# A change to a kernel

A Trainium2 kernel in Tile for eight cores. Each change is traced through the code before it is run; then its result is given, and at the end why.

## The inputs

From the reference program:

~~~python
D_MODEL = 1024
BATCH = 1
SEQ = 1024
DEPTH = 1
ATTN_WIDTH = D_MODEL // 2
ATTN_HEAD_DIM = 64
N_ATTN_HEADS = ATTN_WIDTH // ATTN_HEAD_DIM
MLSTM_WIDTH = D_MODEL - ATTN_WIDTH
N_MLSTM_HEADS = 4
MLSTM_HEAD_DIM = MLSTM_WIDTH // N_MLSTM_HEADS
MLSTM_CHUNK = 64
CONV_WIDTH = 4
DILATED_PATTERNS = ((128, 1), (512, 4), (2048, 16))
ATTN_BLOCK = 128
ATTN_SCALE = ATTN_HEAD_DIM ** -0.5
D_FF = ((8 * D_MODEL // 3 + 255) // 256) * 256
N_MOD = 6
RMS_EPS = 1e-6
IN_SPLITS = (ATTN_WIDTH, ATTN_WIDTH, ATTN_WIDTH,
             MLSTM_WIDTH, MLSTM_WIDTH, MLSTM_WIDTH,
             MLSTM_WIDTH,
             N_MLSTM_HEADS, N_MLSTM_HEADS)
IN_COLS = sum(IN_SPLITS)
kernel_name = "hymba_dilated_attn_mlstm_adaln_block"
_drawn_inputs = setup_float32
def setup_float32(seed: int = 0) -> dict:
    key = jax.random.key(0)
    ks = jax.random.split(key, 20)
    f32 = jnp.float32
    D = D_MODEL
    def nrm(k, shape, scale):
        return jax.random.normal(k, shape, f32) * scale
    b_ada = nrm(ks[15], (DEPTH, N_MOD * D), 0.02)
    gate_cols = jnp.zeros((N_MOD, D), f32).at[2].set(1.0).at[5].set(1.0).reshape(-1)
    b_ada = b_ada + gate_cols
    f_bias = jnp.linspace(3.0, 6.0, N_MLSTM_HEADS, dtype=f32)[None, :]
    return {
        "x": nrm(ks[0], (BATCH, SEQ, D), 1.0),
        "c": nrm(ks[1], (BATCH, D), 1.0),
        "g_mix": 1.0 + nrm(ks[2], (DEPTH, D), 0.02),
        "w_in": nrm(ks[3], (DEPTH, D, IN_COLS), D ** -0.5),
        "w_conv": nrm(ks[4], (DEPTH, CONV_WIDTH, 2 * MLSTM_WIDTH), CONV_WIDTH ** -0.5),
        "b_conv": nrm(ks[5], (DEPTH, 2 * MLSTM_WIDTH), 0.02),
        "b_igate": nrm(ks[6], (DEPTH, N_MLSTM_HEADS), 0.1),
        "b_fgate": f_bias + nrm(ks[7], (DEPTH, N_MLSTM_HEADS), 0.1),
        "q_norm_g": 1.0 + nrm(ks[8], (DEPTH, ATTN_HEAD_DIM), 0.02),
        "k_norm_g": 1.0 + nrm(ks[9], (DEPTH, ATTN_HEAD_DIM), 0.02),
        "mlstm_norm_g": 1.0 + nrm(ks[10], (DEPTH, MLSTM_WIDTH), 0.02),
        "w_out": nrm(ks[11], (DEPTH, D, D), D ** -0.5),
        "g_ffn": 1.0 + nrm(ks[12], (DEPTH, D), 0.02),
        "w_gate": nrm(ks[13], (DEPTH, D, D_FF), D ** -0.5),
        "w_up": nrm(ks[14], (DEPTH, D, D_FF), D ** -0.5),
        "w_down": nrm(ks[16], (DEPTH, D_FF, D), D_FF ** -0.5),
        "w_ada": nrm(ks[17], (DEPTH, D, N_MOD * D), 0.1 * D ** -0.5),
        "b_ada": b_ada,
    }
def setup_float32(seed=0):
    import zlib
    import numpy as np
    out = dict(_drawn_inputs(seed))
    spreads = {}
    factors = {'g_mix': 4.175,
     'b_conv': 55.541,
     'b_igate': 200.0,
     'q_norm_g': 8.0,
     'k_norm_g': 8.0,
     'mlstm_norm_g': 18.813,
     'g_ffn': 4.129}
    for name, (base, spread) in spreads.items():
        noise = np.random.default_rng([zlib.crc32(name.encode()), seed]).standard_normal(out[name].shape)
        drawn = base * np.exp(spread * noise) if base else spread * noise
        out[name] = __import__('jax').numpy.asarray(drawn.astype(out[name].dtype))
    for name, factor in factors.items():
        out[name] = (out[name] * factor).astype(out[name].dtype)
    return out
def setup_inputs():
    return {k: jnp.asarray(v).astype(jnp.bfloat16) for k, v in setup_float32(0).items()}
~~~

## The kernel

This version passes the check below.

~~~python
import math
import numpy as np
import ml_dtypes
from concourse import mybir, bass
from concourse.libnrt import PhysicalAddress, get_dma_mask_from_physical
from concourse.replica_groups import logical_to_physical_core_id
A8 = ("core_a", "core_b", "hbm")
RG = [list(range(8))]
BF = mybir.dt.bfloat16
F16 = mybir.dt.float16
F32 = mybir.dt.float32
ACT = mybir.ActivationFunctionType
ALU = mybir.AluOpType
AX = mybir.AxisListType
EPS = 1e-6
NEG = -1e30
def input_shard_spec():
    return {
        "w_ada": (None, A8, None),
        "c": (None, A8),
        "w_gate": (None, None, ("core_a", "core_b")),
        "w_up": (None, None, ("core_a", "core_b")),
    }
def _mult(rel):
    m = ((rel >= 0) & (rel <= 128)).astype(np.float64)
    m += (rel >= 0) & (rel <= 512) & (rel % 4 == 0)
    m += (rel >= 0) & (rel % 16 == 0)
    return m
def _constants():
    k = np.arange(128)[:, None]
    u = np.arange(1024)[None, :]
    m = _mult(u - k)
    with np.errstate(divide="ignore"):
        key_major = np.where(m > 0, np.log(m), NEG)
    query_major = np.where(_mult(k - (u - 896)) > 0, 0.0, NEG)
    ident = np.eye(128)
    cbf = np.concatenate([ident, key_major, query_major], axis=1).astype(ml_dtypes.bfloat16)
    j = np.arange(128)[None, :]
    tri = (k <= j).astype(np.float32)
    cf = np.concatenate([ident.astype(np.float32), tri], axis=1).astype(np.float32)
    late = np.where(k > j, -NEG, 0.0).astype(np.float32)
    zero, full = np.zeros((128, 128), np.float32), np.full((128, 128), -NEG, np.float32)
    mask2 = np.stack([np.concatenate([late, full], 1), np.concatenate([zero, late], 1)]).astype(np.float32)
    sel = (np.arange(8)[None, :, None] == 2 * np.arange(4)[None, None, :] + np.arange(2)[:, None, None]).astype(np.float32)
    return cbf, cf, mask2, sel
def kernel(tc, ins, outs):
    nc = tc.nc
    out = outs[0]
    cbf_np, cf_np, mask2_np, sel_np = _constants()
    cbf_d = nc.inline_tensor(cbf_np, name="cbf")
    cf_d = nc.inline_tensor(cf_np, name="cf")
    mask2_d = nc.inline_tensor(mask2_np, name="mask2")
    sel_d = nc.inline_tensor(sel_np, name="sel")
    pid = nc.partition_id()
    half = pid % 2
    head = pid // 2
    w_in = ins["w_in"][0].rearrange("(k p) c -> p k c", p=128)
    x = ins["x"][0]
    ENG = mybir.EngineType
    with (
        tc.sbuf_pool(name="w", bufs=1) as W,
        tc.sbuf_pool(name="s", bufs=1) as S,
        tc.sbuf_pool(name="t2", bufs=2) as T2,
        tc.psum_pool(name="ps", bufs=2) as PS,
        tc.manual_schedule(engines={ENG.PE, ENG.Activation, ENG.DVE, ENG.Pool}),
    ):
        def ps_one(name, shape=(128, 512), dt=F32):
            return PS.tile(list(shape), dt, name=name, tag="one", bufs=8)
        def after(load, anchor):
            tc.add_manual_dep(load.ins, anchor.ins.name, mybir.DependencyInfo(mybir.DependencyClass.Sync, mybir.DependencyReason.DATA), reason="hold back prefetch")
        c_t = S.tile([128, 1], BF, name="c_t")
        wada = W.tile([128, 6144], BF, name="wada", tag="wada")
        nc.sync.dma_start(out=wada[:, 0:2048], in_=ins["w_ada"][0][:, 0:2048])
        nc.sync.dma_start(out=c_t[:], in_=ins["c"].rearrange("o p -> p o"))
        onesf = S.tile([128, 128], F32, name="onesf")
        nc.vector.memset(onesf[:], 1.0)
        warm = S.tile([1, 2], F32, name="warm")
        nc.scalar.activation(out=warm[:, 1:2], in_=onesf[0:1, 0:1], func=ACT.Silu)
        xt = W.tile([128, 8, 1024], BF, name="xt", tag="xt")
        for b in range(4):
            nc.sync.dma_start(out=xt[:, b, :], in_=x[b * 128:(b + 1) * 128, :])
        cbf = W.tile([128, 128 + 2048], BF, name="cbf_t")
        nc.scalar.dma_start(out=cbf[:, 0:128], in_=cbf_d[:, 0:128])
        ident = cbf[:, 0:128]
        bT = cbf[:, 128:1152]
        bQ = cbf[:, 1152:2176]
        prow = S.tile([64, 128], BF, name="prow")
        nc.scalar.dma_start(out=prow[0:48, :], in_=ins["b_ada"].rearrange("o (t p) -> (o t) p", p=128))
        nc.scalar.dma_start(out=prow[48:56, :], in_=ins["g_mix"].rearrange("o (t p) -> (o t) p", p=128))
        nc.scalar.dma_start(out=prow[56:64, :], in_=ins["g_ffn"].rearrange("o (t p) -> (o t) p", p=128))
        gb = S.tile([128, 2], BF, name="gb")
        prow2 = S.tile([16, 128], BF, name="prow2")
        nc.vector.memset(prow2[:], 0.0)
        nhalf = S.tile([128, 8], F32, name="nhalf")
        nc.vector.memset(nhalf[:], -0.5)
        zrow = S.tile([128, 1], BF, name="zrow")
        nc.vector.memset(zrow[:], 0.0)
        hT = W.tile([128, 8, 1028], F16, name="hT", tag="hT")
        nc.vector.memset(hT[:, :, 0:4], 0.0)
        kraw = S.tile([128, 1028], BF, name="kraw", tag="kraw")
        nc.vector.memset(kraw[:, 0:4], 0.0)
        va1 = S.tile([128, 8, 66], BF, name="va1")
        vm1 = S.tile([128, 8, 130], BF, name="vm1")
        nc.vector.memset(va1[:, :, 64:66], 1.0)
        nc.vector.memset(vm1[:, :, 128:130], 1.0)
        kT = S.tile([66, 1024], F16, name="kT", tag="kT")
        qT = S.tile([66, 1024], F16, name="qT", tag="qT")
        identh = S.tile([128, 128], F16, name="identh")
        nc.vector.tensor_copy(out=identh[:], in_=ident)
        epsc = S.tile([128, 1], F32, name="epsc")
        nc.vector.memset(epsc[:], EPS)
        onec = S.tile([128, 128], BF, name="onec")
        nc.vector.memset(onec[:], 1.0)
        qraw = S.tile([128, 4, 132], BF, name="qraw")
        kc = S.tile([128, 1024], BF, name="kc", tag="kc")
        qc = S.tile([128, 4, 128], BF, name="qc")
        th = S.tile([128, 4, 128], F32, name="th")
        xg = S.tile([128, 2, 8], F32, name="xg")
        ssq = S.tile([128, 8, 2], F32, name="ssq")
        rsq = S.tile([128, 8, 2], F32, name="rsq")
        atk = S.tile([128, 8, 128], BF, name="atk")
        xh = W.tile([128, 8, 1024], F16, name="xh", tag="wd1")
        ss = S.tile([128, 8], F32, name="ss")
        rs = S.tile([128, 8], F32, name="rs")
        pT_all = W.tile([128, 4608], BF, name="pT_all")
        pofs = [kb * 1024 - 64 * kb * (kb - 1) for kb in range(8)]
        mx = S.tile([128, 8], F32, name="mx")
        mx2 = S.tile([128, 8], F32, name="mx2")
        mneg = S.tile([128, 8, 2], F16, name="mneg")
        catA = S.tile([128, 8, 128], BF, name="catA")
        catM = S.tile([128, 4, 2, 128], BF, name="catM")
        mods = S.tile([128, 48], F32, name="mods")
        par = S.tile([128, 64], F32, name="par")
        par2 = S.tile([128, 16], F32, name="par2")
        wi = W.tile([128, 8, 712], BF, name="wi")
        NTOK = 328
        def rsqrt_mean(dst, ssum, n, width):
            t = T2.tile([128, 8], F32, name="rsq_t", tag="rsq", bufs=4)
            nc.gpsimd.tensor_scalar(out=t[:, 0:width], in0=ssum, scalar1=1.0 / n, scalar2=EPS, op0=ALU.mult, op1=ALU.add)
            nc.gpsimd.tensor_tensor(out=dst, in0=t[:, 0:width], in1=nhalf[:, 0:width], op=ALU.pow)
        cs = S.tile([128, 1], BF, name="cs")
        nc.scalar.activation(out=cs[:], in_=c_t[:], func=ACT.Silu)
        def ada_partial(lo, hi):
            n = hi - lo
            pm = ps_one("pm", (128, n))
            for t in range(lo, hi):
                nc.tensor.matmul(pm[:, t - lo:t - lo + 1], lhsT=wada[:, t * 128:(t + 1) * 128], rhs=cs[:], start=True, stop=True)
            mp = S.tile([128, n], F32, name=f"mp{lo}")
            nc.vector.tensor_copy(out=mp[:], in_=pm[:])
            ma = S.tile([128, 8, n], F32, name=f"ma{lo}")
            with tc.collective(replica_groups=RG, shared_outs=[ma[:]], sems=1) as cc:
                (recv,) = cc.sems
                cc.remote_dma_broadcast_einops(ma[:], mp[:], remote_sem=recv, repeat="R p f -> S p R f")
                cc.wait_inc(recv, 16, acquire=[ma[:]])
            gate_t = S.tile([1, 1], F32, name=f"gate{lo}")
            return ma, nc.gpsimd.tensor_copy(out=gate_t[:], in_=mp[0:1, 0:1])
        def ada_finish(lo, hi, ma):
            nc.vector.tensor_reduce(out=mods[:, lo:hi], in_=ma[:].rearrange("p r t -> p t r"), axis=AX.X, op=ALU.add)
            nc.vector.tensor_tensor(out=mods[:, lo:hi], in0=mods[:, lo:hi], in1=par[:, lo:hi], op=ALU.add)
        maA, gateA = ada_partial(0, 16)
        pparam = ps_one("pparam", (128, 64), BF)
        nc.tensor.transpose(out=pparam[:], in_=prow[:], identity=ident[0:64, 0:64])
        nc.vector.tensor_copy(out=par[:], in_=pparam[:])
        def held(**kw):
            after(nc.sync.dma_start(**kw), gateA)
        def load_wi(lo, n, off):
            held(out=wi[:, :, lo:lo + n], in_=w_in[:, :, off if isinstance(off, slice) else bass.ds(off, n)])
        wc = ins["w_conv"][0]
        load_wi(0, 64, pid * 64)
        load_wi(64, 64, 512 + pid * 64)
        load_wi(128, 64, 1024 + pid * 64)
        load_wi(192, 128, 2560 + head * 128)
        load_wi(320, 8, slice(3584, 3592))
        held(out=gb[:, 0:1], in_=ins["b_igate"][:, bass.ds(head, 1)].to_broadcast([128, 1]))
        held(out=gb[:, 1:2], in_=ins["b_fgate"][:, bass.ds(head, 1)].to_broadcast([128, 1]))
        held(out=xt[:, 4, :], in_=x[512:640, :])
        held(out=xt[:, 5, :], in_=x[640:768, :])
        held(out=prow2[8:9, 0:64], in_=ins["q_norm_g"][:, :])
        held(out=prow2[9:10, 0:64], in_=ins["k_norm_g"][:, :])
        held(out=xt[:, 6, :], in_=x[768:896, :])
        held(out=xt[:, 7, :], in_=x[896:1024, :])
        held(out=prow2[0:4, :], in_=wc[:, bass.ds(head * 128, 128)])
        held(out=prow2[4:8, :], in_=wc[:, bass.ds(512 + head * 128, 128)])
        for a in range(2):
            held(out=prow2[10 + a:11 + a, :], in_=ins["b_conv"][:, bass.ds(512 * a + head * 128, 128)])
        load_wi(328, 128, 2048 + head * 128)
        held(out=cbf[:, 1152:2176], in_=cbf_d[:, 1152:2176])
        held(out=wada[:, 2048:6144], in_=ins["w_ada"][0][:, 2048:6144])
        cf = W.tile([128, 256], F32, name="cf_t")
        held(out=cf[:], in_=cf_d[:, :])
        identf, tri = cf[:, 0:128], cf[:, 128:256]
        held(out=cbf[:, 128:1152], in_=cbf_d[:, 128:1152])
        load_wi(456, 128, 1536 + head * 128)
        load_wi(584, 128, 3072 + head * 128)
        ng = S.tile([128, 128], BF, name="ng")
        held(out=ng[:], in_=ins["mlstm_norm_g"][:, bass.ds(head * 128, 128)].to_broadcast([128, 128]))
        mask2 = S.tile([128, 2, 128], F32, name="mask2_t")
        sel = S.tile([8, 4], F32, name="sel_t")
        held(out=sel[:], in_=sel_d[bass.ds(half, 1), :, :].rearrange("o r i -> (o r) i"))
        held(out=mask2[:], in_=mask2_d[bass.ds(half, 1), :, :].rearrange("o p (a t) -> (o p) a t", a=2))
        pts = {}
        pt2 = {}
        pws = {}
        def sq_x(b):
            if b not in (1, 3, 4, 6):
                junk = T2.tile([128, 1024], BF, name="junk", tag="junk")
                nc.scalar.activation(out=junk[:], in_=xt[:, b, :], func=ACT.Square, accum_out=ss[:, b:b + 1])
            else:
                junk = T2.tile([128, 1024], BF, name="junkv", tag="junk")
                nc.vector.tensor_tensor_reduce(out=junk[:], in0=xt[:, b, :], in1=xt[:, b, :], scale=1.0, scalar=0.0, op0=ALU.mult, op1=ALU.add, accum_out=ss[:, b:b + 1])
            rsqrt_mean(rs[:, b:b + 1], ss[:, b:b + 1], 1024, 1)
        def nrm_x(b):
            nc.vector.tensor_scalar(out=xh[:, b, :], in0=xt[:, b, :], scalar1=rs[:, b:b + 1], scalar2=None, op0=ALU.mult)
        def x_T(b):
            if b % 4 == 0:
                for j in range(4):
                    pts[j] = ps_one(f"pt{j}", (128, 2, 512), F16)
            b4 = b % 4
            for k in range(8):
                nc.tensor.transpose(out=pts[k // 2][:, k % 2, b4 * 128:(b4 + 1) * 128], in_=xh[:, b, k * 128:(k + 1) * 128], identity=identh[:])
        def ev_hT(hh):
            for k in (0, 4, 6, 1, 5, 2, 7, 3):
                src = pts[k // 2][:, k % 2, :]
                dst = hT[:, k, 4 + hh * 512:4 + hh * 512 + 512]
                if k in (4, 5, 7):
                    nc.scalar.activation(out=dst, in_=src, func=ACT.Identity, scale=sc1[:, k:k + 1], bias=mods[:, k:k + 1])
                else:
                    nc.vector.tensor_scalar(out=dst, in0=src, scalar1=sc1[:, k:k + 1], scalar2=mods[:, k:k + 1], op0=ALU.mult, op1=ALU.add)
        toks = {}
        def tp(b):
            pw = ps_one("pw", (128, NTOK))
            for n, k in enumerate((0, 4, 1, 6, 5, 2, 7, 3)):
                nc.tensor.matmul(pw[:], lhsT=hT[:, k, 4 + b * 128:132 + b * 128], rhs=wi[:, k, 0:NTOK], start=n == 0, stop=n == 7)
            for a in range(2):
                junk = T2.tile([128, 64], BF, name="sqj", tag="sqj")
                nc.scalar.activation(out=junk[:], in_=pw[:, a * 64:a * 64 + 64], func=ACT.Square, accum_out=ssq[:, b, a:a + 1])
            toks[b] = T2.tile([128, NTOK], F32, name="tok", tag="tok", bufs=3)
            nc.scalar.copy(out=toks[b][:], in_=pw[:])
            rsqrt_mean(rsq[:, b, :], ssq[:, b, :], 64, 2)
            nc.gpsimd.tensor_copy(out=va1[:, b, 0:64], in_=toks[b][:, 128:192])
            nc.gpsimd.tensor_copy(out=vm1[:, b, 0:128], in_=toks[b][:, 192:320])
        qks = {}
        def qkn(b):
            for g in range(2):
                nc.vector.tensor_scalar(out=xg[:, g, b:b + 1], in0=toks[b][:, bass.ds(320 + 4 * g + head, 1)], scalar1=gb[:, g:g + 1], scalar2=None, op0=ALU.add)
            qks[b] = T2.tile([128, 2, 64], F16, name="qk", tag="qk", bufs=4)
            nc.vector.tensor_tensor(out=qks[b][:], in0=toks[b][:, 0:128].rearrange("p (a d) -> p a d", a=2), in1=rsq[:, b, :].unsqueeze(2).to_broadcast([128, 2, 64]), op=ALU.mult)
        def qkT(b):
            if b % 4 == 0:
                pt2[0] = ps_one("pt2", (64, 2, 512), F16)
            for a in range(2):
                nc.tensor.transpose(out=pt2[0][:, a, (b % 4) * 128:(b % 4) * 128 + 128], in_=qks[b][:, a, :], identity=identh[:])
        def ev_qk(hh):
            nc.vector.tensor_scalar(out=kT[0:64, hh * 512:hh * 512 + 512], in0=pt2[0][:, 1, :], scalar1=gqk[:, 0:1], scalar2=None, op0=ALU.mult)
            nc.vector.tensor_scalar(out=qT[0:64, hh * 512:hh * 512 + 512], in0=pt2[0][:, 0, :], scalar1=par2[0:64, 8:9], scalar2=None, op0=ALU.mult)
        pks = {}
        def km(hh, lo=0, hi=8):
            if lo == 0:
                pks[hh] = ps_one("pk")
            for k in range(lo, hi):
                nc.tensor.matmul(pks[hh][:], lhsT=wi[:, k, 328:456], rhs=hT[:, k, 4 + hh * 512:516 + hh * 512], start=k == 0, stop=k == 7)
            if hi == 8:
                nc.scalar.copy(out=kraw[:, 4 + hh * 512:516 + hh * 512], in_=pks[hh][:])
        def qm(hh):
            pq = ps_one("pq", (128, 2, 132))
            for i2 in range(2):
                off = 1 + (hh * 4 + i2 * 2) * 128
                for k in range(8):
                    nc.tensor.matmul(pq[:, i2, 0:131], lhsT=wi[:, k, 456:584], rhs=hT[:, k, bass.ds(half * 128 + off, 131)], start=k == 0, stop=k == 7)
            nc.scalar.copy(out=qraw[:, 2 * hh:2 * hh + 2, 0:131], in_=pq[:, :, 0:131])
        def og(hh):
            po = ps_one("po", (128, 2, 128))
            for i2 in range(2):
                off = 4 + (hh * 4 + i2 * 2) * 128
                for k in range(8):
                    nc.tensor.matmul(po[:, i2, :], lhsT=hT[:, k, bass.ds(half * 128 + off, 128)], rhs=wi[:, k, 584:712], start=k == 0, stop=k == 7)
            nc.scalar.activation(out=th[:, 2 * hh:2 * hh + 2, :], in_=po[:], func=ACT.Tanh, scale=0.5)
        convs = {}
        def conv_silu(src, taps, row, dst, name):
            pc = ps_one("pc")
            for j in range(4):
                nc.tensor.matmul(pc[:], lhsT=dw[:, taps + j, :], rhs=src(j), start=j == 0, stop=j == 3)
            tk = T2.tile([128, 512], F32, name="tk", tag="f2k", bufs=3)
            nc.scalar.activation(out=tk[:], in_=pc[:], func=ACT.Tanh, scale=0.5, bias=hbias[:, row:row + 1])
            (nc.vector if name == "q" else nc.gpsimd).tensor_scalar(out=tk[:], in0=tk[:], scalar1=1.0, scalar2=None, op0=ALU.add)
            convs[name] = lambda: nc.vector.scalar_tensor_tensor(out=dst, in0=pc[:], scalar=par2[:, 10 + row:11 + row], in1=tk[:], op0=ALU.add, op1=ALU.mult)
        def conv_k(hh):
            conv_silu(lambda j: kraw[:, 1 + hh * 512 + j:513 + hh * 512 + j], 4, 1, kc[:, hh * 512:hh * 512 + 512], f"k{hh}")
        def conv_q():
            conv_silu(lambda j: qraw[:, :, j:j + 128], 0, 0, qc[:].rearrange("p i t -> p (i t)"), "q")
        p1s = {}
        def p1_mm(qb):
            L = (qb + 1) * 128
            p1s[qb] = []
            for n in range(0, L, 512):
                e = min(L, n + 512)
                pp = ps_one("p1")
                nc.tensor.matmul(pp[:, 0:e - n], lhsT=qT[0:64, qb * 128:(qb + 1) * 128], rhs=kT[0:64, n:e], start=True, stop=True)
                p1s[qb].append((n, e, pp))
        def p1_max(qb):
            L = (qb + 1) * 128
            for n, e, pp in p1s[qb]:
                mjunk = T2.tile([128, 512], BF, name="mjunk", tag="mjunk")
                acc = (mx if n == 0 else mx2)[:, qb:qb + 1]
                nc.vector.tensor_tensor_reduce(out=mjunk[:, 0:e - n], in0=pp[:, 0:e - n], in1=bQ[:, 1024 - L + n:1024 - L + e], scale=1.0, scalar=-3e38, op0=ALU.add, op1=ALU.max, accum_out=acc)
        def p1(qb):
            p1_mm(qb)
            p1_max(qb)
        def neg_max(g):
            gs = slice(4 * g, 4 * g + 4)
            if g == 1:
                nc.vector.tensor_tensor(out=mx[:, gs], in0=mx[:, gs], in1=mx2[:, gs], op=ALU.max)
            nc.vector.tensor_scalar(out=mneg[:, gs, 0], in0=mx[:, gs], scalar1=-1.0 / 64, scalar2=None, op0=ALU.mult)
            nc.vector.scalar_tensor_tensor(out=mneg[:, gs, 1], in0=mx[:, gs], scalar=-1.0 / 64, in1=mneg[:, gs, 0], op0=ALU.mult, op1=ALU.subtract)
        def max_T(g):
            pmt = ps_one("pmt", (66, 512), F16)
            for b4 in range(4):
                nc.tensor.transpose(out=pmt[64:66, b4 * 128:(b4 + 1) * 128], in_=mneg[:, 4 * g + b4, :], identity=identh[:])
            if g:
                nc.scalar.copy(out=qT[64:66, 512:1024], in_=pmt[64:66, :])
            else:
                nc.vector.tensor_copy(out=qT[64:66, 0:512], in_=pmt[64:66, :])
        def p2(g, kb):
            lo = max(kb * 128, g * 512)
            hi = (g + 1) * 512
            n = hi - lo
            u = lo - kb * 128
            pp = ps_one("p2")
            nc.tensor.matmul(pp[:, 0:n], lhsT=kT[:, kb * 128:(kb + 1) * 128], rhs=qT[:, lo:hi], start=True, stop=False)
            nc.tensor.matmul(pp[:, 0:n], lhsT=ident, rhs=bT[:, u:u + n], start=False, stop=True)
            nc.scalar.activation(out=pT_all[:, pofs[kb] + u:pofs[kb] + u + n], in_=pp[:, 0:n], func=ACT.Exp)
        def pv_mm(g):
            pv = ps_one("pv", (128, 4, 66))
            for b4 in range(4):
                qb = 4 * g + b4
                for kb in range(qb + 1):
                    o = pofs[kb] + (qb - kb) * 128
                    nc.tensor.matmul(pv[:, b4, 0:65], lhsT=pT_all[:, o:o + 128], rhs=va1[:, kb, 0:65], start=kb == 0, stop=kb == qb)
            rd = T2.tile([128, 4], F32, name="rd", tag="rd")
            nc.vector.reciprocal(out=rd[:], in_=pv[:, :, 64])
            nc.vector.tensor_tensor(out=atk[:, 4 * g:4 * g + 4, bass.ds(half * 64, 64)], in0=pv[:, :, 0:64], in1=rd[:].unsqueeze(2).to_broadcast([128, 4, 64]), op=ALU.mult)
        def pv_T(g):
            pat = ps_one("pat", (128, 512), BF)
            for b4 in range(4):
                nc.tensor.transpose(out=pat[:, b4 * 128:(b4 + 1) * 128], in_=atk[:, 4 * g + b4, :], identity=ident)
            nc.vector.tensor_copy(out=catA[:, 4 * g:4 * g + 4, :], in_=pat[:].rearrange("p (b t) -> p b t", b=4))
        pwarm = ps_one("pwarm")
        for _ in range(7):
            nc.tensor.matmul(pwarm[:], lhsT=wada[:, 0:128], rhs=wada[:, 0:512], start=True, stop=True)
        sq_x(0)
        sq_x(1)
        nrm_x(0)
        x_T(0)
        sq_x(2)
        sq_x(3)
        for b in range(1, 4):
            nrm_x(b)
            x_T(b)
        ada_finish(0, 16, maA)
        sc1 = S.tile([128, 8], F32, name="sc1")
        nc.vector.scalar_tensor_tensor(out=sc1[:], in0=mods[:, 8:16], scalar=1.0, in1=par[:, 48:56], op0=ALU.add, op1=ALU.mult)
        nc.gpsimd.memset(kT[64:66, :], 64.0)
        nc.gpsimd.memset(atk[:], 0.0)
        ev_hT(0)
        sq_x(4)
        sq_x(5)
        tp(0)
        nrm_x(4)
        sq_x(6)
        tp(1)
        x_T(4)
        nrm_x(5)
        sq_x(7)
        x_T(5)
        nrm_x(6)
        qkn(0)
        tp(2)
        qkT(0)
        x_T(6)
        nrm_x(7)
        qkn(1)
        x_T(7)
        ev_hT(1)
        tp(3)
        qkT(1)
        qkn(2)
        km(0)
        ppar2 = ps_one("ppar2", (128, 16), BF)
        nc.tensor.transpose(out=ppar2[:], in_=prow2[:], identity=ident[0:16, 0:16])
        nc.vector.tensor_copy(out=par2[:], in_=ppar2[:])
        hbias = S.tile([128, 2], F32, name="hbias")
        nc.vector.tensor_scalar(out=hbias[:], in0=par2[:, 10:12], scalar1=0.5, scalar2=None, op0=ALU.mult)
        gqk = S.tile([64, 1], F32, name="gqk")
        nc.vector.tensor_scalar(out=gqk[:], in0=par2[0:64, 9:10], scalar1=0.125, scalar2=None, op0=ALU.mult)
        maB, gateB = ada_partial(16, 48)
        xo = W.tile([128, 1024], BF, name="xo")
        wo = W.tile([128, 8, 1024], BF, name="wo", tag="wo")
        wgu = W.tile([128, 8, 768], BF, name="wgu")
        after(nc.sync.dma_start(out=xo[:], in_=x[bass.ds(pid * 128, 128), :]), gateB)
        after(nc.sync.dma_start(out=wo[:], in_=ins["w_out"][0].rearrange("(r p) d -> p r d", p=128)), gateB)
        wgs, wus = (ins[nm][0].rearrange("(k p) f -> p k f", p=128) for nm in ("w_gate", "w_up"))
        for dst, src, off, n in ((0, wgs, half * 384, 320), (384, wus, half * 384, 256), (320, wus, half * 384 + 256, 64), (640, wgs, 320, 64), (704, wus, 320, 64)):
            cols = slice(off, off + n) if isinstance(off, int) else bass.ds(off, n)
            after(nc.sync.dma_start(out=wgu[:, :, dst:dst + n], in_=src[:, :, cols]), gateB)
        wd = [None] * 3
        wd_src = ins["w_down"][0].rearrange("(q f) d -> f q d", q=4)
        def load_wd(j, tag, gate):
            wd[j] = W.tile([128, 8, 1024], BF, name=f"wd{j}", tag=tag)
            n = 128 if j < 2 else 64
            for h in range(2):
                f0 = h * 384 + j * 128
                after(nc.sync.dma_start(out=wd[j][0:n, h::2, :], in_=wd_src[f0:f0 + n, :, :]), gate)
                if j == 2:
                    after(nc.sync.dma_start(out=wd[j][64:128, h::2, :], in_=wd_src[320:384, :, :]), gate)
        load_wd(0, "xt", gateB)
        load_wd(1, "wd1", gateB)
        tp(4)
        qkT(2)
        qkn(3)
        qkT(3)
        ev_qk(0)
        tp(5)
        for qb in range(4):
            p1(qb)
        qkn(4)
        neg_max(0)
        nc.scalar.activation(out=warm[:, 0:1], in_=onesf[0:1, 0:1], func=ACT.Exp)
        tp(6)
        qkT(4)
        tp(7)
        qkn(5)
        max_T(0)
        qkT(5)
        km(1, 0, 2)
        p2(0, 0)
        p2(0, 1)
        qkn(6)
        qkn(7)
        gl = S.tile([128, 6, 8], F32, name="gl")
        lf, lfx = gl[:, 3, :], gl[:, 4, :]
        nc.vector.scalar_tensor_tensor(out=gl[:, 0, :], in0=xg[:, 1, :], scalar=-1.0, in1=xg[:, 1, :], op0=ALU.mult, op1=ALU.min)
        nc.scalar.activation(out=gl[:, 1, :], in_=gl[:, 0, :], func=ACT.Exp)
        nc.scalar.activation(out=gl[:, 2, :], in_=gl[:, 1, :], func=ACT.Ln, bias=1.0)
        qkT(6)
        qkT(7)
        ev_qk(1)
        p2(0, 2)
        p2(0, 3)
        dw = S.tile([128, 8, 128], BF, name="dw", tag="dw")
        for j in (4, 5, 6, 7, 0, 1, 2, 3):
            nc.gpsimd.tensor_scalar(out=dw[:, j, :], in0=ident, scalar1=par2[:, j:j + 1], scalar2=None, op0=ALU.mult)
        km(1, 2, 5)
        p1_mm(4)
        p1_mm(5)
        p1_max(4)
        nc.vector.scalar_tensor_tensor(out=lf, in0=xg[:, 1, :], scalar=0.0, in1=gl[:, 2, :], op0=ALU.min, op1=ALU.subtract)
        nc.vector.tensor_tensor_scan(out=gl[:, 5, :], data0=onesf[:, 0:8], data1=lf, initial=0.0, op0=ALU.mult, op1=ALU.add)
        nc.vector.tensor_tensor(out=lfx, in0=gl[:, 5, :], in1=lf, op=ALU.subtract)
        Rw = S.tile([8, 128], F32, name="Rw")
        E8 = S.tile([1, 8], F32, name="E8")
        nc.vector.memset(E8[:, 0:1], 0.0)
        Mrow = S.tile([8, 128], F32, name="Mrow")
        def max_rows():
            pr = ps_one("pr", (8, 128))
            nc.tensor.transpose(out=pr[:], in_=Ac[:], identity=identf)
            nc.vector.tensor_tensor_scan(out=Rw[:], data0=zrow[0:8, :].to_broadcast([8, 128]), data1=pr[:], initial=0.0, op0=ALU.max, op1=ALU.max)
        def max_blocks():
            p8 = ps_one("p8", (1, 8))
            nc.tensor.transpose(out=p8[:], in_=Rw[:, 127:128], identity=identf[0:8, 0:8])
            nc.vector.tensor_tensor_scan(out=E8[:, 1:8], data0=zrow[0:1, :].to_broadcast([1, 7]), data1=p8[:, 0:7], initial=0.0, op0=ALU.max, op1=ALU.max)
        def max_join():
            pe = ps_one("pe", (8, 1))
            nc.tensor.transpose(out=pe[:], in_=E8[:], identity=identf[0:1, 0:1])
            nc.vector.tensor_scalar(out=Mrow[:], in0=Rw[:], scalar1=pe[:], scalar2=None, op0=ALU.max)
        Mo = S.tile([128, 4, 128], F32, name="Mo")
        mc = S.tile([128, 4], F32, name="mc")
        def max_bcast():
            pMo = ps_one("pMo", (128, 4, 128))
            for i in range(4):
                nc.tensor.matmul(pMo[:, i, :], lhsT=sel[:, i:i + 1].to_broadcast([8, 128]), rhs=Mrow[:], start=True, stop=True)
            pMc = ps_one("pMc", (128, 8))
            nc.tensor.transpose(out=pMc[:], in_=Mrow[:], identity=identf[0:8, 0:8])
            nc.vector.tensor_copy(out=Mo[:], in_=pMo[:])
            nc.vector.tensor_tensor(out=mc[:].unsqueeze(2), in0=pMc[:].rearrange("p (i a) -> p i a", a=2)[:, :, bass.ds(half, 1)], in1=Fc[:].rearrange("p (i a) -> p i a", a=2)[:, :, bass.ds(half, 1)], op=ALU.add)
        DS = {}
        def decayed(j):
            i0 = j // 2
            n = 4 - i0
            p3 = ps_one("p3", (128, 4, 128))
            nc.tensor.matmul(p3[:, 0:n, :], lhsT=kc[:, j * 128:(j + 1) * 128], rhs=qc[:, i0:4, :], start=True, stop=True)
            DS[j] = S.tile([128, n, 128], BF, name=f"DS{j}")
            nc.vector.scalar_tensor_tensor(out=DS[j][:], in0=p3[:, 0:n, :], scalar=0.25 * 128 ** -0.5, in1=Dxs[j], op0=ALU.mult, op1=ALU.mult)
        hss = S.tile([128, 4], F32, name="hss")
        hrs = S.tile([128, 4], F32, name="hrs")
        hb = S.tile([128, 4, 128], BF, name="hb")
        phs = {}
        def ph_mm(g):
            ph = ps_one("ph", (128, 2, 130))
            phs[g] = ph
            for i2 in range(2):
                i = 2 * g + i2
                for j in range(2 * i + 2):
                    nc.tensor.matmul(ph[:, i2, 0:129], lhsT=DS[j][:, i - j // 2, :], rhs=vm1[:, j, 0:129], start=j == 0, stop=j == 2 * i + 1)
        dens = {}
        def ph_chain(g):
            ph = phs[g]
            nq = T2.tile([128, 2], F32, name="nq", tag="nq")
            nc.vector.tensor_copy(out=nq[:], in_=ph[:, :, 128])
            for i2 in range(2):
                junk = T2.tile([128, 128], BF, name="hj", tag="hj")
                nc.scalar.activation(out=junk[:], in_=ph[:, i2, 0:128], func=ACT.Square, accum_out=hss[:, 2 * g + i2:2 * g + i2 + 1])
            den = T2.tile([128, 2], F32, name="den", tag="den")
            nc.vector.tensor_tensor(out=den[:], in0=nq[:], in1=Eo[:, 2 * g:2 * g + 2], op=ALU.max)
            nc.vector.scalar_tensor_tensor(out=den[:], in0=nq[:], scalar=-1.0, in1=den[:], op0=ALU.mult, op1=ALU.max)
            dens[g] = den
        def ph_scale(g):
            den = dens[g]
            de2 = T2.tile([128, 2], F32, name="de2", tag="de2")
            nc.vector.scalar_tensor_tensor(out=de2[:], in0=den[:], scalar=EPS, in1=den[:], op0=ALU.mult, op1=ALU.mult)
            nc.vector.scalar_tensor_tensor(out=de2[:], in0=hss[:, 2 * g:2 * g + 2], scalar=1.0 / 128, in1=de2[:], op0=ALU.mult, op1=ALU.add)
            nc.scalar.activation(out=hrs[:, 2 * g:2 * g + 2], in_=de2[:], func=ACT.Abs_reciprocal_sqrt)
        phts = {}
        def ph_T(g):
            pht = ps_one("pht", (128, 2, 128), BF)
            for i2 in range(2):
                i = 2 * g + i2
                nc.vector.scalar_tensor_tensor(out=hb[:, i, :], in0=phs[g][:, i2, 0:128], scalar=hrs[:, i:i + 1], in1=ogn[:, i, :], op0=ALU.mult, op1=ALU.mult)
                nc.tensor.transpose(out=pht[:, i2, :], in_=hb[:, i, :], identity=ident)
            phts[g] = pht
        def ph_cat(g):
            nc.scalar.copy(out=catM[:, 2 * g:2 * g + 2, :, :], in_=phts[g][:].unsqueeze(2).to_broadcast([128, 2, 2, 128]))
        Dx_all = W.tile([128, 20, 128], F32, name="Dx_all", tag="wada")
        dofs = [0, 4, 8, 11, 14, 16, 18, 19]
        Dxs = [Dx_all[:, dofs[j]:dofs[j] + 4 - j // 2, :] for j in range(8)]
        def decay_rest(j):
            nc.scalar.activation(out=Dxs[j][:, 1:4 - j // 2, :], in_=Mo[:, j // 2 + 1:4, :], func=ACT.Exp, scale=-1.0, bias=Ac[:, j:j + 1])
        def decay_masked(j):
            nc.scalar.activation(out=Dxs[j][:, 0, :], in_=Mm[:, j % 2, j // 2, :], func=ACT.Exp, scale=-1.0, bias=Ac[:, j:j + 1])
        km(1, 5, 8)
        p1_max(5)
        p1_mm(6)
        p1_max(6)
        p1_mm(7)
        p1_max(7)
        pF = ps_one("pF", (128, 8))
        nc.tensor.matmul(pF[:], lhsT=tri, rhs=lf, start=True, stop=False)
        nc.tensor.matmul(pF[:], lhsT=onesf[:], rhs=lfx, start=False, stop=True)
        neg_max(1)
        conv_k(0)
        Fc = S.tile([128, 8], F32, name="Fc")
        nc.vector.tensor_copy(out=Fc[:], in_=pF[:])
        Ac = S.tile([128, 8], F32, name="Ac")
        nc.vector.tensor_tensor(out=Ac[:], in0=xg[:, 0, :], in1=Fc[:], op=ALU.subtract)
        qm(0)
        max_T(1)
        max_rows()
        convs["k0"]()
        qm(1)
        max_blocks()
        p2(1, 0)
        p2(1, 1)
        max_join()
        conv_q()
        p2(1, 2)
        max_bcast()
        Mm = S.tile([128, 2, 4, 128], F32, name="Mm", tag="of")
        for a in range(2):
            nc.gpsimd.tensor_tensor(out=Mm[:, a], in0=Mo[:], in1=mask2[:, a:a + 1, :].to_broadcast([128, 4, 128]), op=ALU.add)
        convs["q"]()
        conv_k(1)
        p2(1, 3)
        convs["k1"]()
        decay_rest(0)
        pv_mm(0)
        p2(1, 4)
        og(0)
        p2(1, 5)
        decay_rest(1)
        decay_masked(0)
        decay_masked(1)
        p2(1, 6)
        decayed(0)
        p2(1, 7)
        decayed(1)
        decay_rest(2)
        decay_masked(2)
        og(1)
        decay_rest(3)
        decay_masked(3)
        decayed(2)
        decayed(3)
        pv_mm(1)
        Eo = S.tile([128, 4], F32, name="Eo")
        nc.scalar.activation(out=Eo[:], in_=mc[:], func=ACT.Exp, scale=-1.0)
        for j in (4, 5):
            decay_rest(j)
            decay_masked(j)
        pv_T(0)
        pv_T(1)
        rA = S.tile([128, 8, 128], BF, name="rA", tag="kT")
        rM = S.tile([128, 8, 128], BF, name="rM", tag="qT")
        with tc.collective(replica_groups=RG, shared_outs=[rA[:], rM[:]], sems=2) as cc:
            cc.remote_dma_broadcast_einops(rA[:], catA[:], remote_sem=cc.sems[0], rearrange="R p S f -> S p R f")
            cc.wait_inc(cc.sems[0], 16, acquire=[rA[:]])
            ogn = th
            nc.gpsimd.tensor_scalar(out=ogn[:], in0=th[:], scalar1=0.5, scalar2=0.5, op0=ALU.mult, op1=ALU.add)
            nc.gpsimd.tensor_tensor(out=ogn[:], in0=ogn[:], in1=ng[:].unsqueeze(1).to_broadcast([128, 4, 128]), op=ALU.mult)
            ph_mm(0)
            for j in (6, 7):
                decay_masked(j)
            for j in (4, 5, 6, 7):
                decayed(j)
            nc.scalar.activation(out=warm[:, 0:1], in_=onesf[0:1, 0:1], func=ACT.Abs_reciprocal_sqrt)
            ph_chain(0)
            ph_scale(0)
            ph_mm(1)
            ph_chain(1)
            ph_scale(1)
            xoT = S.tile([128, 8, 128], BF, name="xoT")
            pxo = ps_one("pxo", (128, 8, 128), BF)
            for d in range(8):
                nc.tensor.transpose(out=pxo[:, d, :], in_=xo[:, d * 128:(d + 1) * 128], identity=ident)
            ph_T(0)
            ph_cat(0)
            ph_T(1)
            ph_cat(1)
            nc.scalar.copy(out=xoT[:], in_=pxo[:])
            cc.remote_dma_broadcast_einops(rM[:], catM[:].rearrange("p i a f -> p (i a) f"), remote_sem=cc.sems[1], rearrange="R p S f -> S p R f")
            cc.wait_inc(cc.sems[1], 16, acquire=[rM[:]])
        rA2 = S.tile([128, 4, 128], BF, name="rA2")
        nc.vector.tensor_tensor(out=rA2[:], in0=rA[:, 0:8:2, :], in1=rA[:, 1:8:2, :], op=ALU.add)
        ada_finish(16, 48, maB)
        sc2 = S.tile([128, 8], F32, name="sc2")
        nc.vector.scalar_tensor_tensor(out=sc2[:], in0=mods[:, 32:40], scalar=1.0, in1=par[:, 56:64], op0=ALU.add, op1=ALU.mult)
        pO = [ps_one(f"pO{n}", (128, 4, 128)) for n in range(2)]
        for d in range(8):
            for r in range(4):
                nc.tensor.matmul(pO[d // 4][:, d % 4, :], lhsT=wo[:, r, d * 128:(d + 1) * 128], rhs=rA2[:, r, :], start=r == 0 and d % 4 == 0, stop=False, skip_group_check=True)
        x1T = S.tile([128, 8, 128], F32, name="x1T")
        sqT = S.tile([128, 8, 128], BF, name="sqT")
        pss = ps_one("pss", (128, 128))
        def ssum(d):
            nc.tensor.matmul(pss[:], lhsT=onec[:], rhs=sqT[:, d, :], start=d == 0, stop=d == 7)
        for d in range(8):
            for r in range(4):
                nc.tensor.matmul(pO[d // 4][:, d % 4, :], lhsT=wo[:, 4 + r, d * 128:(d + 1) * 128], rhs=rM[:, bass.ds(half + 2 * r, 1), :].rearrange("p o f -> p (o f)"), start=False, stop=r == 3 and d % 4 == 3, skip_group_check=True)
        for d in range(8):
            nc.vector.scalar_tensor_tensor(out=x1T[:, d, :], in0=pO[d // 4][:, d % 4, :], scalar=mods[:, 16 + d:17 + d], in1=xoT[:, d, :], op0=ALU.mult, op1=ALU.add)
            nc.scalar.activation(out=sqT[:, d, :], in_=x1T[:, d, :], func=ACT.Square)
            ssum(d)
        rs2 = S.tile([128, 128], F32, name="rs2")
        nc.scalar.activation(out=rs2[:], in_=pss[:], func=ACT.Abs_reciprocal_sqrt, scale=1.0 / 1024, bias=epsc[:])
        h2 = S.tile([128, 8, 128], F16, name="h2", tag="kraw")
        hA = W.tile([128, 8 * 1024], F16, name="hA", tag="hT")
        HP = [(0, 1), (1, 2), (2, 4), (4, 6), (6, 8)]
        hAp = [hA[:, lo * 1024:hi * 1024].rearrange("p (r k t) -> p r k t", r=8, k=hi - lo) for lo, hi in HP]
        def hA_k(k, rs_):
            q = next(i for i, (lo, hi) in enumerate(HP) if lo <= k < hi)
            return hAp[q][:, rs_, k - HP[q][0], :]
        for d in range(8):
            hq = T2.tile([128, 128], F32, name="hq", tag="hq", bufs=3)
            nc.vector.scalar_tensor_tensor(out=hq[:], in0=x1T[:, d, :], scalar=sc2[:, d:d + 1], in1=rs2[:], op0=ALU.mult, op1=ALU.mult)
            nc.scalar.activation(out=h2[:, d, :], in_=hq[:], func=ACT.Identity, bias=mods[:, 24 + d:25 + d])
        with tc.collective(replica_groups=RG, shared_outs=[hA[:]], sems=len(HP)) as cc:
            for q, (lo, hi) in enumerate(HP):
                cc.remote_dma_broadcast_einops(hAp[q], h2[:, lo:hi, :], remote_sem=cc.sems[q], repeat="R p k f -> S p R k f")
            for q in range(len(HP)):
                cc.wait_inc(cc.sems[q], 16, acquire=[hAp[q]])
        gate_t = S.tile([1, 1], F32, name="gate_h2")
        gateH = nc.gpsimd.tensor_copy(out=gate_t[:], in_=h2[0:1, 7, 0:1])
        load_wd(2, "wo", gateH)
        x1 = S.tile([128, 1024], F32, name="x1", tag="x1")
        for n in range(2):
            px = ps_one("px")
            for t4 in range(4):
                nc.tensor.transpose(out=px[:, t4 * 128:(t4 + 1) * 128], in_=x1T[:, 4 * n + t4, :], identity=identf)
            nc.scalar.copy(out=x1[:, n * 512:(n + 1) * 512], in_=px[:])
        gtf = S.tile([128, 1024], F32, name="gtf")
        for n in range(2):
            pg = ps_one("pg")
            for t4 in range(4):
                t = 4 * n + t4
                nc.tensor.transpose(out=pg[:, t4 * 128:(t4 + 1) * 128], in_=mods[:, 40 + t:41 + t].to_broadcast([128, 128]), identity=identf)
            nc.scalar.copy(out=gtf[:, n * 512:(n + 1) * 512], in_=pg[:])
        nc.scalar.activation(out=warm[:, 1:2], in_=onesf[0:1, 0:1], func=ACT.Silu)
        hid_r = []
        def exchange_hid(j, hid):
            hr = S.tile([128, 8, 128], BF, name=f"hr{j}")
            with tc.collective(replica_groups=RG, shared_outs=[hr[:]], sems=1) as cc:
                (recv,) = cc.sems
                cc.remote_dma_broadcast_einops(hr[:], hid[:], remote_sem=recv, rearrange="R p S f -> S p R f")
                cc.wait_inc(recv, 16, acquire=[hr[:]])
            hid_r.append(hr)
        for j in range(2):
            hid = S.tile([128, 8, 128], BF, name=f"hid{j}", tag="hid", bufs=2)
            pp = [[ps_one(f"pgu{a}{p}") for a in range(2)] for p in range(2)]
            def gate_up(a, p, k):
                nc.tensor.matmul(pp[p][a][:], lhsT=wgu[:, k, a * 384 + j * 128:a * 384 + (j + 1) * 128], rhs=hA_k(k, slice(4 * p, 4 * p + 4)), start=k == 0, stop=k == 7)
            def hidden(p):
                sg = T2.tile([128, 512], F32, name="sg", tag="f2k", bufs=3)
                nc.scalar.activation(out=sg[:], in_=pp[p][0][:], func=ACT.Silu)
                nc.vector.tensor_tensor(out=hid[:, 4 * p:4 * p + 4, :].rearrange("p r t -> p (r t)"), in0=pp[p][1][:], in1=sg[:], op=ALU.mult)
            if j == 0:
                for k in range(8):
                    for a in range(2):
                        for p in range(2):
                            gate_up(a, p, k)
                hidden(0)
                hidden(1)
            else:
                for p in range(2):
                    for a in range(2):
                        for k in range(8):
                            gate_up(a, p, k)
                    hidden(p)
            exchange_hid(j, hid)
        hid = S.tile([128, 8, 128], BF, name="hid2", tag="kc")
        nc.gpsimd.memset(hid[64:128], 0.0)
        for p in range(3):
            pj = ps_one(f"pj{p}")
            rs_ = slice(4 * p, 4 * p + 4) if p < 2 else bass.ds(half * 4, 4)
            f0, out0 = (256, 0) if p < 2 else (640, 64)
            for k in range(8):
                nc.tensor.matmul(pj[:], lhsT=wgu[:, k, f0:f0 + 128], rhs=hA_k(k, rs_), start=k == 0, stop=k == 7)
            sg = T2.tile([128, 512], F32, name="sg", tag="f2k", bufs=3)
            nc.scalar.activation(out=sg[64:128, :], in_=pj[0:64, :], func=ACT.Silu)
            nc.vector.tensor_tensor(out=hid[out0:out0 + 64, rs_, :], in0=pj[64:128, :].rearrange("p (r t) -> p r t", r=4), in1=sg[64:128, :].rearrange("p (r t) -> p r t", r=4), op=ALU.mult)
        exchange_hid(2, hid)
        PC = [(c * 256, c * 256 + 256) for c in range(4)]
        NP = len(PC)
        pD = [ps_one(f"pD{c}", (128, hi - lo)) for c, (lo, hi) in enumerate(PC)]
        ob = S.tile([128, 1024], BF, name="ob", tag="dw")
        of = S.tile([128, 1024], F32, name="of", tag="of")
        fin_t = W.tile([128, 7, 1024], BF, name="fin_t", tag="hT")
        ov = out[0].rearrange("(r p) d -> p r d", r=8)
        def down(c, j):
            lo, hi = PC[c]
            for r in range(8):
                nc.tensor.matmul(pD[c][:], lhsT=hid_r[j][:, r, :], rhs=wd[j][:, r, lo:hi], start=j == 0 and r == 0, stop=j == 2 and r == 7)
        def finish(c):
            sl = slice(*PC[c])
            nc.vector.tensor_tensor(out=of[:, sl], in0=pD[c][:], in1=gtf[:, sl], op=ALU.mult)
            nc.vector.tensor_tensor(out=ob[:, sl], in0=of[:, sl], in1=x1[:, sl], op=ALU.add)
        with tc.collective(replica_groups=RG, shared_outs=[fin_t[:]], sems=NP) as cc:
            for c in range(2):
                for j in range(2):
                    down(c, j)
            for c in range(NP):
                if c >= 2:
                    down(c, 0)
                    down(c, 1)
                down(c, 2)
                finish(c)
            for arm in tc.SwitchCoreId([ENG.Pool, ENG.SP], n=256):
                me = arm.logical % 8
                base = arm.logical - me
                phys = [logical_to_physical_core_id(base + r, arm.node_id_4) for r in range(8)]
                masks = [get_dma_mask_from_physical(p, phys[0]) for p in phys]
                dst = PhysicalAddress.from_phys(phys[0], node_id=arm.node_id_4)
                if me == 0:
                    cc.wait_entry_barrier(synchronizes=[fin_t[:]])
                for c, (lo, hi) in enumerate(PC):
                    if me:
                        cc.remote_dma(fin_t[:, me - 1, lo:hi], ob[:, lo:hi], remote_sem=cc.sems[c], pid=dst.pnc, routing_id=dst.rid, dma_engine_mask=masks[me])
                    else:
                        nc.sync.dma_start(out=ov[:, 0, lo:hi], in_=ob[:, lo:hi])
                        cc.wait_inc(cc.sems[c], sum(m.bit_count() for m in masks[1:]), acquire=[fin_t[:, :, lo:hi]])
                        nc.sync.dma_start(out=ov[:, 1:8, lo:hi], in_=fin_t[:, :, lo:hi])
~~~

## The check

Each version is built for the chip and then run in the instruction-level simulator with its race detector on. The run must end, and the outputs must be finite and agree with the reference within bounds. A version can fail by a data race, a semaphore race, a deadlock, NaN or inf, wrong values, a read of memory that it has not written, or a refusal by the build. The simulator fills memory that was never written with NaN and refuses most reads of bytes that still belong to an earlier tile. Tile gives a tile its slot at its first write; tiles of one tag take their slots in the order in which the code first writes them, while other ready work may be reordered; a deadlock over slots is found when the kernel is built.

## Change 1, to the kernel above

~~~diff
--- before.py
+++ after.py
@@ -166,6 +166,8 @@
         def load_wi(lo, n, off):
             held(out=wi[:, :, lo:lo + n], in_=w_in[:, :, off if isinstance(off, slice) else bass.ds(off, n)])
         wc = ins["w_conv"][0]
+        for b in range(4, 8):
+            held(out=xt[:, b, :], in_=x[b * 128:(b + 1) * 128, :])
         load_wi(0, 64, pid * 64)
         load_wi(64, 64, 512 + pid * 64)
         load_wi(128, 64, 1024 + pid * 64)
@@ -173,12 +175,8 @@
         load_wi(320, 8, slice(3584, 3592))
         held(out=gb[:, 0:1], in_=ins["b_igate"][:, bass.ds(head, 1)].to_broadcast([128, 1]))
         held(out=gb[:, 1:2], in_=ins["b_fgate"][:, bass.ds(head, 1)].to_broadcast([128, 1]))
-        held(out=xt[:, 4, :], in_=x[512:640, :])
-        held(out=xt[:, 5, :], in_=x[640:768, :])
         held(out=prow2[8:9, 0:64], in_=ins["q_norm_g"][:, :])
         held(out=prow2[9:10, 0:64], in_=ins["k_norm_g"][:, :])
-        held(out=xt[:, 6, :], in_=x[768:896, :])
-        held(out=xt[:, 7, :], in_=x[896:1024, :])
         held(out=prow2[0:4, :], in_=wc[:, bass.ds(head * 128, 128)])
         held(out=prow2[4:8, :], in_=wc[:, bass.ds(512 + head * 128, 128)])
         for a in range(2):
@@ -202,7 +200,7 @@
         pt2 = {}
         pws = {}
         def sq_x(b):
-            if b not in (1, 3, 4, 6):
+            if b not in (1, 3, 7):
                 junk = T2.tile([128, 1024], BF, name="junk", tag="junk")
                 nc.scalar.activation(out=junk[:], in_=xt[:, b, :], func=ACT.Square, accum_out=ss[:, b:b + 1])
             else:
@@ -356,31 +354,31 @@
         for b in range(1, 4):
             nrm_x(b)
             x_T(b)
+        sq_x(4)
+        sq_x(5)
         ada_finish(0, 16, maA)
         sc1 = S.tile([128, 8], F32, name="sc1")
         nc.vector.scalar_tensor_tensor(out=sc1[:], in0=mods[:, 8:16], scalar=1.0, in1=par[:, 48:56], op0=ALU.add, op1=ALU.mult)
         nc.gpsimd.memset(kT[64:66, :], 64.0)
         nc.gpsimd.memset(atk[:], 0.0)
+        nrm_x(4)
+        x_T(4)
         ev_hT(0)
-        sq_x(4)
-        sq_x(5)
+        sq_x(6)
+        nrm_x(5)
+        x_T(5)
+        sq_x(7)
         tp(0)
-        nrm_x(4)
-        sq_x(6)
+        nrm_x(6)
+        x_T(6)
         tp(1)
-        x_T(4)
-        nrm_x(5)
-        sq_x(7)
-        x_T(5)
-        nrm_x(6)
+        nrm_x(7)
+        x_T(7)
         qkn(0)
         tp(2)
+        ev_hT(1)
         qkT(0)
-        x_T(6)
-        nrm_x(7)
         qkn(1)
-        x_T(7)
-        ev_hT(1)
         tp(3)
         qkT(1)
         qkn(2)
~~~

### Trace

1. The hunks in order.
 - DMA list: a loop `for b in range(4, 8)` of `held(out=xt[:, b, :], ...)` now comes before `load_wi(0, 64, ...)`.
 - The four separate `held` loads of `xt` blocks 4 to 7 are removed.
 - `sq_x`: the vector set becomes `(1, 3, 7)`, so blocks 4 and 6 move to `nc.scalar` and 7 to `nc.vector`. Tag `junk` and `ss` are touched.
 - Schedule: `sq_x(4)`, `sq_x(5)` go before `ada_finish(0, 16, maA)`; `nrm_x(4)`, `x_T(4)` go before `ev_hT(0)`; the remaining `sq_x`, `nrm_x`, `x_T` calls move around `tp(0)` to `tp(2)`; `ev_hT(1)` moves ahead of `qkT(0)`. These touch `pts`, tag `one` (8 slots), `xh`, `hT`, `toks`.

2. Loads. For b = 4 the slice is `x[512:640, :]`, for b = 7 `x[896:1024, :]`; these equal the removed lines. Each still passes through `held`, hence `after(..., gateA)`, and `gateA` exists by then. All four blocks have one writer before `sq_x(4)` to `sq_x(7)` read them. This closes.

3. `sq_x`. Is every operand legal on its new engine? Block 4 becomes `nc.scalar.activation(... func=ACT.Square, accum_out=ss[:, 4:5])`, the form block 0 has; block 7 becomes `tensor_tensor_reduce` with both inputs the same SBUF slice, so one quadrant. `junk` and `junkv` share tag `junk` with two slots, each written and released by one instruction. `ss[:, 7:8]` is written before `rsqrt_mean` reads it. Closed by `rsqrt_mean(rs[:, b:b + 1], ss[:, b:b + 1], 1024, 1)`, in the same call.

4. `x_T(4)` before `ev_hT(0)`. The function starts `if b % 4 == 0: for j in range(4): pts[j] = ps_one(f"pt{j}", (128, 2, 512), F16)`. At b = 0 this puts four tiles into `pts[0..3]`; blocks 0 to 3 fill columns 0:128, 128:256, 256:384, 384:512 of each half. At b = 4 the test holds again, so all four dictionary entries are replaced by new tiles. Does `ev_hT(0)` still find the old ones? Its line is `src = pts[k // 2][:, k % 2, :]`, looked up when the call is traced, with no group index and no saved copy. It therefore gets the tiles of blocks 4 to 7.

5. What those tiles hold at that point in the code. Only `x_T(4)` has written, with `b4 = 0`: `pts[k // 2][:, k % 2, 0:128]`. `x_T(5)`, `x_T(6)` and `x_T(7)` come after `ev_hT(0)` in the code, so the dependency runs from the read to those later writes. First trip of `ev_hT(0)`, k = 0: `nc.vector.tensor_scalar` reads 512 f16 columns of half 0, of which 128:512 have no earlier writer in this tile. Middle trip, k = 1 (half 1 of `pts[0]`), has the same gap; last, k = 3, reads `pts[1]` half 1 with the same gap. All eight trips read 384 unwritten columns.

6. Could the bank hold bytes anyway? Tag `one` so far: `pm`, `pparam`, `pwarm`, then the first `pt0` to `pt3`: seven tiles. If slots are taken in rotation, the new `pt0` takes the eighth, never written, so columns 128:512 read NaN; the new `pt1`, `pt2`, `pt3` follow `pm`, `pparam`, `pwarm`. `pwarm` filled its whole bank, so that read meets an earlier tile's bytes, while `pm` covers 64 bytes per partition and `pparam` 128. Whichever free slots are chosen, the columns are never written or belong to an older tile.

7. Is there a deadlock over slots instead? The old `pt0` to `pt3` now have no reader, so they are released after their last transposes; the new tiles wait on earlier tiles only. `ev_hT(0)` waits on `x_T(4)`, which waits on `nrm_x(4)`, `rs` and the `xt` load; none waits on `ev_hT(0)`. No cycle appears.

8. Remaining moves. `tok` has three slots; `tp(3)` needs the first one back, and `qkn(0)`, its vector reader, comes before `tp(3)`, so the slot returns. `ev_hT(1)` follows `x_T(7)`, so its own read is complete. `qkT(0)` allocates `pt2` after that, with older tiles read. These close. Tokens 0 to 511 of `hT` would however be filled from block 4 and unwritten columns, never from blocks 0 to 3.

9. Weighing. The fault is in program order and met on every schedule: the first `ev_hT` reads the freshly rebound `pts` with only a quarter of its columns written. NaN in `hT` and wrong values would follow from it, but the read itself comes first. The forecast is a refused read of unwritten or earlier-tile PSUM bytes.

Verdict before the run: it reads memory that it has not written, or goes out of bounds (chance of passing: 2 in 100).

### Result

The version read memory that it had not written, or went out of bounds.

~~~text
concourse.bass_interp.WorkerFailure: Worker process crashed during simulation: 1 (exit code 1), 2 (exit code 1), 4 (exit code 1), 5 (exit code 1), 8 (exit code 1)
Worker 1 raised RuntimeError: Attempt to read data for psum tensor pt0_326 (id: 8) accessed memory that's partially uninitialized
(The other workers' errors are in this exception's `raised`, and on stderr.)
~~~

## Trying a fix

Steps 4 to 6 already found this: `pt0_326` matches the second `pt0`, bound by `x_T(4)`, which `ev_hT(0)` reads with 384 of 512 columns unwritten. Keying `pts` by half as well lets both groups stay live and keeps the early transpose.

~~~diff
--- before.py
+++ after.py
@@ -213,11 +213,11 @@
             if b % 4 == 0:
                 for j in range(4):
-                    pts[j] = ps_one(f"pt{j}", (128, 2, 512), F16)
+                    pts[b // 4, j] = ps_one(f"pt{j}", (128, 2, 512), F16)
             b4 = b % 4
             for k in range(8):
-                nc.tensor.transpose(out=pts[k // 2][:, k % 2, b4 * 128:(b4 + 1) * 128], in_=xh[:, b, k * 128:(k + 1) * 128], identity=identh[:])
+                nc.tensor.transpose(out=pts[b // 4, k // 2][:, k % 2, b4 * 128:(b4 + 1) * 128], in_=xh[:, b, k * 128:(k + 1) * 128], identity=identh[:])
         def ev_hT(hh):
             for k in (0, 4, 6, 1, 5, 2, 7, 3):
-                src = pts[k // 2][:, k % 2, :]
+                src = pts[hh, k // 2][:, k % 2, :]
                 dst = hT[:, k, 4 + hh * 512:4 + hh * 512 + 512]
                 if k in (4, 5, 7):
~~~

`ev_hT(0)` now reads the tiles that blocks 0 to 3 filled, and `ev_hT(1)` those of blocks 4 to 7. The new risk is slots: four old and four new tiles fill all eight of tag `one`. `pm`, `pparam` and `pwarm` are free by then, and `ev_hT(0)` precedes `tp(0)`, so its `pw` gets an old tile's slot. No cycle is seen; a fault hidden behind the first remains possible. Chance of passing: 90 in 100.

The patched version passed the check.

The run confirms the cause and that eight live tiles in tag `one` bring no slot deadlock; the patched version was not run on a chip. The patch cures the fault and gives up no part of the change: each `ev_hT` call reads its own group, with no added wait written in. `pt2[0]` is rebound in the same way and could be keyed too; it is safe now because `ev_qk(0)` stands before `qkT(4)`.

## Why change 1 failed

The deciding rule comes from the code: a Python name in a kernel is resolved when its line is traced, so a lookup without a group index gives the tile bound last. Before the change `ev_hT(0)` stood before `x_T(4)`, and so each lookup met its own group.

A chip would be harmed too: the `hT` columns for tokens 0 to 511 would take block 4 in the first 128 and stale PSUM in the rest, since the Trainium skill's page "PSUM — Partial Sum Buffer" says that nothing resets the data within a process. That is wrong output; it was not run.

The trace in hindsight. The forecast was right, and by the right cause. Steps 4 and 5 decided it, and both hold. Step 6 counts the seven earlier tiles correctly. Which slot each new tile takes rests on that step's own "if", and the message, which names only a `pt0`, does not settle it; the conclusion of the step does not depend on it. The failing run reached the simulator, so the build found no deadlock over slots, as step 7 expected. The patched version, in which the old tiles keep their readers, passed as well.

To carry over. When a change moves a producer of the next group ahead of a consumer of the last one, check every Python dictionary or name through which the consumer finds its tile: a key without the group index gives it the newer tile.
